# Rotary embedding kernel: slab 3 divided into two passes, with the scalar engine's bf16 casts and slab 1's widening copy rescheduled

A Trainium2 kernel in Tile, reviewed for correctness before it was run.

## The reference

~~~python
import numpy as np
def setup_inputs():
    batch, seq, dim = 16, 512, 1024
    num_heads = 16
    return {
        "x": np.random.randn(batch, seq, dim).astype(np.float32),
        "cos": np.random.randn(seq, dim // num_heads // 2).astype(np.float32),
        "sin": np.random.randn(seq, dim // num_heads // 2).astype(np.float32),
        "num_heads": num_heads,
    }
def reference(x: np.ndarray, cos: np.ndarray, sin: np.ndarray, num_heads: int) -> np.ndarray:
    batch, seq, dim = x.shape
    head_dim = dim // num_heads
    half_dim = head_dim // 2
    x = x.reshape(batch, seq, num_heads, head_dim)
    x1, x2 = x[..., :half_dim], x[..., half_dim:]
    cos = cos[None, :, None, :]
    sin = sin[None, :, None, :]
    rotated = np.concatenate([
        x1 * cos - x2 * sin,
        x1 * sin + x2 * cos
    ], axis=-1)
    return rotated.astype(np.float32)
import numpy as _np_drawn
_drawn = setup_inputs
def setup_inputs():
    _np_drawn.random.seed(119921227)
    return _drawn()
~~~

## The kernel before

This version passed the check below.

~~~python
import dataclasses
from contextlib import ExitStack
import concourse.bass as bass
import concourse.tile as tile
from concourse import bass_utils, masks, mybir
from concourse._compat import with_exitstack
@with_exitstack
def kernel_body(
    ctx: ExitStack,
    tc: tile.TileContext,
    x: bass.AP,
    cos: bass.AP,
    sin: bass.AP,
    num_heads: int,
    out: bass.AP,
):
    nc = tc.nc
    P = nc.NUM_PARTITIONS
    batch, seq, dim = x.shape
    nh = num_heads
    hd = dim // nh
    half = hd // 2
    bf16 = mybir.dt.bfloat16
    f32 = mybir.dt.float32
    nb = 2
    nslabs = batch // nb
    rpp = nb * seq // P
    W = rpp * dim
    TP = seq // (2 * rpp)
    TS = P // TP
    TW = 2 * rpp * half
    out_flat = out.rearrange("b s h d -> b s (h d)")
    singles = ctx.enter_context(tc.tile_pool(name="singles", bufs=1))
    pairs = ctx.enter_context(tc.tile_pool(name="pairs", bufs=3))
    psum = ctx.enter_context(tc.tile_pool(
        name="psum", bufs=1, space=bass.MemoryType.PSUM))
    def view(t, offset, *dims):
        return dataclasses.replace(t, offset=t.offset + offset,
                                   ap=[t.ap[0], *[list(d) for d in dims]])
    places = [pairs.tile([P, 2 * W], f32, tag="pair", name="pair") for _ in range(3)]
    def here(s, n=1):
        return view(places[s // 2 % 3], s % 2 * W, (1, n * W))
    def there(t, s, n=1):
        return bass.AP(tensor=t.tensor, offset=t.offset + s // 2 * 2 * P * W + s % 2 * W,
                       ap=[[2 * W, P], [1, n * W]])
    def issue(out, in_):
        tc.keep_in_program_order(nc.sync.dma_start(out=out, in_=in_))
    def load(s, n=1, parts=slice(None)):
        issue(here(s, n)[parts], there(x, s, n)[parts])
    def store(s, n=1, parts=slice(None)):
        issue(there(out_flat, s, n)[parts], here(s, n)[parts])
    EVEN, ODD = slice(0, P, 2), slice(1, P, 2)
    blank = singles.tile([1, 3 * P], f32, tag="blank")
    nc.vector.memset(view(blank, 0, (1, P)), 0.0)
    for i, (t, src) in enumerate(((out_flat, None), (cos, 1), (sin, 2))):
        far = bass.AP(tensor=t.tensor, offset=t.offset, ap=[[P, 1], [1, P]])
        near = view(blank, i * P, (1, P))
        tc.keep_in_program_order(nc.scalar.dma_start(
            out=near if src else far, in_=far if src else near))
    load(0)
    cos_sb = singles.tile([P, TW], f32, tag="cos_sb")
    sin_sb = singles.tile([P, TW], f32, tag="sin_sb")
    for t, src in ((cos_sb, cos), (sin_sb, sin)):
        nc.vector.memset(t, 0.0)
        issue(t[::TS], bass.AP(
            tensor=src.tensor, offset=src.offset, ap=[[TW, TP], [1, TW]]))
    load(1)
    for s in (2, 4):
        load(s, 2)
    pick = singles.tile([P, 2 * P], bf16, tag="pick")
    nc.gpsimd.memset(pick, 0.0)
    for g in range(2):
        part = view(pick, g * P, (TP, P // TP), (1, TP))
        nc.gpsimd.affine_select(
            out=part, in_=part, compare_op=mybir.AluOpType.not_equal,
            fill=1.0 - 2.0 * g, base=0, pattern=[[0, P // TP], [-TS, TP]],
            channel_multiplier=1)
    tab1 = singles.tile([P, 2 * TW], bf16, tag="tab1")
    for i, t in enumerate((cos_sb, sin_sb)):
        nc.vector.tensor_copy(out=view(tab1, i * TW, (1, TW)), in_=t)
    accs, tabs = [], []
    for h in range(2):
        acc = psum.tile([P, 2 * rpp * hd], f32, tag=f"acc{h}", name="acc")
        for i in range(2):
            for f in range(2):
                nc.tensor.matmul(
                    view(acc, i * rpp * hd + f * half, (hd, rpp), (1, half)),
                    view(pick, i * f * P, (1, P)),
                    view(tab1, i * TW + h * rpp * half, (half, rpp), (1, half)),
                    start=True, stop=True)
        accs.append(acc)
        tabs.append(singles.tile([P, 2 * rpp * hd], bf16, tag=f"tab{h}", name="tab"))
    nc.vector.tensor_copy(out=tabs[0], in_=accs[0])
    passes = []
    for s in range(nslabs):
        r = 0
        for n in {0: (4, 4), nslabs - 1: (4, 2, 2)}.get(s, (rpp,)):
            passes.append((s, r, n))
            r += n
    def halves(u):
        s, r, n = u
        t = here(s).bitcast(bf16)
        return [view(t, (2 * r + i * n) * dim, (1, n * dim)) for i in range(2)]
    def cast(u):
        s, r, n = u
        copy(halves(u)[0], view(here(s), r * dim, (1, n * dim)))
    def copy(out, in_):
        tc.keep_in_program_order(nc.scalar.copy(out=out, in_=in_))
    for i, u in enumerate(passes):
        s, r, n = u
        if i == 0:
            cast(u)
            cast(passes[1])
            copy(tabs[1], accs[1])
            cast(passes[2])
        elif s > 0:
            for v in passes:
                if v[0] == s + 1:
                    cast(v)
        lo, up = halves(u)
        for t, a in ((up, 0), (lo, rpp * hd)):
            nc.vector.tensor_mul(
                out=t, in0=lo,
                in1=view(tabs[s % 2], a + r * hd, (hd, n), (0, nh), (1, hd)))
        nc.vector.tensor_add(
            out=up, in0=up, in1=view(lo, half, (hd, n * nh), (-half, 2), (1, half)))
        copy(view(here(s), r * dim, (1, n * dim)), up)
        if s == 1:
            for act in (store, load):
                for parts in (EVEN, ODD):
                    act(0 if act is store else 6, 2, parts)
        elif s % 2 and r + n == rpp:
            store(s - 1, 2)
_INS = ['x', 'cos', 'sin', 'num_heads']
_OUTS = [((16, 512, 16, 64), 'float32')]
_NUMBERS = {'num_heads': 16}
def kernel(**inputs):
    import numpy as _np
    import concourse.bacc as _bacc
    import concourse.tile as _tile
    from concourse import mybir as _mybir
    from concourse.bass_utils import run_bass_kernel_spmd as _run
    nc = _bacc.Bacc("TRN2", target_bir_lowering=False, num_devices=1)
    arrays, args = {}, []
    for name in _INS:
        if name in _NUMBERS:
            args.append(_NUMBERS[name])
            continue
        a = _np.ascontiguousarray(inputs[name])
        if a.dtype.kind in "iu":
            a = a.astype(_np.int64)
        arrays[f"in_{name}_dram"] = a
        args.append(nc.dram_tensor(f"in_{name}_dram", a.shape, _mybir.dt.from_np(a.dtype), kind="ExternalInput").ap())
    for i, (shape, dtype) in enumerate(_OUTS):
        dt = _mybir.dt.from_np(_np.dtype(dtype))
        args.append(nc.dram_tensor(f"out_{i}_dram", shape, dt, kind="ExternalOutput").ap())
    with _tile.TileContext(nc) as tc:
        kernel_body(tc, *args)
    r = _run(nc, [arrays], core_ids=[0])
    got = tuple(r.results[0][f"out_{i}_dram"] for i in range(len(_OUTS)))
    return got[0]
~~~

## The change

The change evens out the scalar engine's work around slabs 1 to 3. Slab 3 becomes two passes of 3 and 5 rows, and the 3-row piece is cast to bf16 early, during slab 1's turn, between two parts of slab 1's widening copy. The remaining 5 rows are cast during slab 2's turn as before, so the vector engine should find slab 3's first pass ready sooner. All other slabs keep their cast-one-slab-ahead schedule.

~~~diff
--- before.py
+++ after.py
@@ -90,12 +90,13 @@
                     start=True, stop=True)
         accs.append(acc)
         tabs.append(singles.tile([P, 2 * rpp * hd], bf16, tag=f"tab{h}", name="tab"))
     nc.vector.tensor_copy(out=tabs[0], in_=accs[0])
+    LATE = 3
     passes = []
     for s in range(nslabs):
         r = 0
-        for n in {0: (4, 4), nslabs - 1: (4, 2, 2)}.get(s, (rpp,)):
+        for n in {0: (4, 4), 3: (LATE, rpp - LATE), nslabs - 1: (4, 2, 2)}.get(s, (rpp,)):
             passes.append((s, r, n))
             r += n
     def halves(u):
         s, r, n = u
@@ -114,18 +115,24 @@
             copy(tabs[1], accs[1])
             cast(passes[2])
         elif s > 0:
             for v in passes:
-                if v[0] == s + 1:
+                if v[0] == s + 1 and v != (3, 0, LATE):
                     cast(v)
         lo, up = halves(u)
         for t, a in ((up, 0), (lo, rpp * hd)):
             nc.vector.tensor_mul(
                 out=t, in0=lo,
                 in1=view(tabs[s % 2], a + r * hd, (hd, n), (0, nh), (1, hd)))
         nc.vector.tensor_add(
             out=up, in0=up, in1=view(lo, half, (hd, n * nh), (-half, 2), (1, half)))
-        copy(view(here(s), r * dim, (1, n * dim)), up)
+        if s == 1:
+            m = (n - 1) * dim
+            copy(view(here(s), 0, (1, m)), view(up, 0, (1, m)))
+            cast((3, 0, LATE))
+            copy(view(here(s), m, (1, dim)), view(up, m, (1, dim)))
+        else:
+            copy(view(here(s), r * dim, (1, n * dim)), up)
         if s == 1:
             for act in (store, load):
                 for parts in (EVEN, ODD):
                     act(0 if act is store else 6, 2, parts)
~~~

## The check

The check is the build for the chip, then a run in the instruction-level simulator with its race detector on. The run must end, and the outputs must be finite and agree with the reference within bounds. The ways it can end:

A. it passes
B. a data race: two accesses to the same memory (SBUF, PSUM or DRAM) that nothing orders, a PSUM bank conflict among them
C. a semaphore race: a wait that different increments can meet, or an increment or clear that is not ordered with a wait and can change what the wait sees
D. deadlock or hang: instructions wait on each other for ever, whether the build finds the cycle, the simulator stops, or the run times out
E. NaN or inf turns up in an output or on the way
F. wrong values: finite, but they differ from the reference by more than the check allows
G. a read of memory that was never written or still holds another tile's data, or an access out of bounds
H. the build refuses the kernel: no space, an operand or instruction that the hardware rules do not allow, or a check of the builder such as low-precision accumulation
I. the chip stops the program with an error

## The review, before the run

Numbers: `half` = 32, `rpp` = 8, `W` = 8192, `nslabs` = 8. The list `passes` is now (0,0,4), (0,4,4), (1,0,8), (2,0,8), (3,0,3), (3,3,5), (4,0,8), (5,0,8), (6,0,8), (7,0,4), (7,4,2), (7,6,2).

**Cast schedule (least trust).** A cast is in place and destructive. It reads `n*dim` f32 words of the slab and writes bf16 into the first half of the same bytes, so each piece must be cast exactly once. Tracing the loop:
- i=0 casts (0,0,4), (0,4,4) and (1,0,8).
- i=1 has s=0 and casts nothing.
- s=1 casts (2,0,8), then (3,0,3) explicitly between the copies.
- s=2 casts (3,3,5); the guard `v != (3, 0, LATE)` skips the early piece.
- u=(3,0,3) has s=3 and casts (4,0,8).
- u=(3,3,5) also has s=3. The test `v[0] == s + 1` holds again, so (4,0,8) is cast a second time.

The branch runs once per pass, not once per slab. Before the change this was harmless: slab 0 was excluded by `elif s > 0`, and slab 7 has no successor. Slab 3 is the first split slab that has both s > 0 and a successor.

**Effect of the second cast.** After the first cast, bytes 0 to 16383 of slab 4 hold 8192 bf16 values. Bytes 16384 to 32767 still hold the f32 data of rows 4 to 7. The second cast reads all 32 KiB as f32.
- For k < 4096, each word is a pair of bf16 values. The odd element sits in the high half, so the result is close to bf16 element 2k+1. Rows 0 to 3 therefore become the odd-indexed elements of rows 0 to 7.
- For k ≥ 4096, the original f32 is read again, so rows 4 to 7 come out right.

Slab 4 is half of pair 2 (batches 8 to 11). The rows at sequence positions 0 to 3 modulo 16 in those batches are wrong. That is 1/16 of the output, with errors of order one. The pairs come from finite normal data, so their f32 reading is finite and no NaN appears. No multiply of slab 4 falls between the two casts, and the dependency Tile tracks orders the second cast after the first, so this is an ordered wrong result and not a race.

**Split widening copy of slab 1.** `up` starts at bf16 element 8192 and `m` = 7168. The first copy writes bf16 positions 0 to 14335. The second reads 15360 to 16383, which are untouched. Within each copy the write index never passes the read index. Safe.

**Slab 3 geometry.** (3,0,3) uses bf16 elements 0 to 6143 and (3,3,5) uses 6144 to 16383. They are disjoint and inside the slab. Table offsets `a + r * hd` with `n` rows stay within 8 rows. Safe.

**Early cast's data.** Slab 3 arrives with slab 2 in `load(s, 2)` for s=2, already needed by the (2,0,8) cast. No new wait cycle arises.

**Stores and reload.** `store(2, 2)` fires only at (3,3,5), through `r + n == rpp`. The s=1 stores follow both parts of the copy. The reload into place 0 follows the stores under Tile's tracking, as before. Safe.

**Space and PSUM.** There are no new tiles: three 64 KiB places plus about 10 KiB of singles, under the roughly 208 KiB that the Trainium skill's "SBUF — State Buffer" page gives as usable. The matmuls and both accumulators are unchanged.

**Build rules.** The operand forms match those already used with n = 2, 4 and 8. n = 3 and 5 add nothing new.

Chances: A 3%, B 1%, C 0.5%, D 1%, E 1%, F 92%, G 0.5%, H 0.5%, I 0.5%.

Forecast: F

## The result

The version gave wrong values.

~~~text
output 0 (16, 512, 16, 64): relative error 3.559e-01 (under 2e-2 is asked for); farthest at (9, 50, 11, 21): 6.5 for -12.372306823730469
~~~

## The repair

A later version passed the same check. Against the failing version:

~~~diff
--- before.py
+++ after.py
@@ -114,7 +114,7 @@
             cast(passes[1])
             copy(tabs[1], accs[1])
             cast(passes[2])
-        elif s > 0:
+        elif s > 0 and not r:
             for v in passes:
                 if v[0] == s + 1 and v != (3, 0, LATE):
                     cast(v)
~~~

## Why

The fault is that slab 4 is cast from f32 to bf16 twice, in place, and the second cast reads what the first one wrote.

The cause is two lines acting together. The changed table gives slab 3 two passes: `3: (LATE, rpp - LATE)`, that is (3,0,3) and (3,3,5). The old branch `elif s > 0:` runs on every pass and casts each `v` with `v[0] == s + 1`. The new condition `v != (3, 0, LATE)` holds back only the piece of slab 3 that is cast early. So the pass (3,0,3) casts (4,0,8), and the pass (3,3,5) casts (4,0,8) again. `tc.keep_in_program_order` holds the two casts in program order, and both come before slab 4's own multiplies in the code, which are not wrapped and follow them through Tile's tracked dependencies.

Before the change this could not happen. The only slabs with more than one pass were slab 0, which `s > 0` excludes, and the last slab, which has no successor.

`cast` is destructive. It reads `view(here(s), r * dim, (1, n * dim))` as f32 and writes `halves(u)[0]`, which for r = 0 starts at the same byte. After the first cast, bytes 0 to 16383 of slab 4 in each partition hold 8192 bf16 values, and bytes 16384 to 32767 still hold rows 4 to 7 in f32.

The second cast reads words 0 to 4095 out of the bf16 data. Such a word has bf16 element 2k+1 in its high half, so it rounds to about that element. Words 4096 to 8191 are still the original f32, so rows 4 to 7 come out right. Rows 0 to 3 receive finite values that belong to other places.

The message fits this. Slab 4 is the first half of each partition's 16 rows in batches 8 to 11, so the damaged rows are sequence positions 0 to 3 modulo 16. The farthest element, (9, 50, 11, 21), is row 512 + 50 = 562 of that pair: partition 35, row 2. That lies inside the damaged region.

The damaged rows are 4 of 16 in 4 of 16 batches, one sixteenth of the output. If unrelated values of equal size replace them, a norm-based relative error would be about sqrt(2/16) = 0.354, and the tool reports 3.559e-01. The metric itself is not printed, so this agreement is support and not proof.

The repair is the one line `elif s > 0 and not r:`. It lets only a slab's first pass cast the next slab. Slab 4 is then cast once, at (3,0,3). Slab 2 still casts (3,3,5), and slab 6 still casts all three passes of slab 7. This cures the fault, because every piece is cast exactly once.

The `LATE` split, the early `cast((3, 0, LATE))` and the split widening copy of slab 1 all stay in the passing version. They do no harm to this check by themselves. The split only exposed the per-pass guard.

The evidence does not include a map of all wrong elements, and no run shows slab 4's buffer between the two casts.

## On a chip

Yes: a chip would compute the same wrong rows, because the second cast is an ordered instruction that really reads bf16 bytes as f32, and no checker rule is involved. This rests on the code, with the Trainium skill's "PSUM — Partial Sum Buffer" page, which says the ScalarE queue is strict FIFO; that the second cast sees the first one's bytes rests on the dependency Tile tracks, not on queue order. No chip run is shown.

## The review in hindsight

The review was right in letter and in cause. The deciding step was to write out `passes` with the new split and list the casts issued on each one. That gave "(4,0,8) is cast a second time" at (3,3,5), summed up as "The branch runs once per pass, not once per slab."

It also asked why the same branch had been harmless before, and found that slab 0 is excluded and slab 7 has no successor.

Its byte-level account of the second cast then separated F from E and B: the bf16 pairs read as finite f32, and the two casts are ordered on one engine. Its prediction of positions 0 to 3 modulo 16 in batches 8 to 11 contains the reported element (9, 50, 11, 21), since 50 modulo 16 is 2.

The lines it cleared, namely the split widening copy, the slab 3 offsets and the stores, remain in the version that passed.

## What to carry to other kernels

When a change splits one loop item into several passes, look at every action in the body that was meant once per item, such as a prefetch, a cast of the next item or a store, and check that its guard names one pass. In this kernel the stores after slab 1's had such a guard (`r + n == rpp`), the `if s == 1` stores rely on slab 1 having one pass, and the casts of the next slab had no such guard. An in-place cast that changes the element size, such as f32 to bf16 here, is not idempotent: list each piece with the trips that cast it and require exactly one. Ordered repeats are no race, so here the fault appeared only in the comparison with the reference.
